# A change to a kernel

A Trainium2 kernel in raw Bass. Each change is traced through the code before it is run; then its result is given, and at the end why.

## The inputs

From the reference program:

~~~python
D_MODEL = 1024
BATCH = 1
SEQ = 1024
DEPTH = 1
CTX_LEN = 256
GRID_W = 64
ROPE_BASE = 10000.0
NORM_EPS = 1e-6
DA_HEADS = 4
DA_QK_DIM = 64
DA_V_DIM = 2 * DA_QK_DIM
DA_WIDTH = DA_HEADS * DA_V_DIM
Q_BLOCK = 128
GLA_HEADS = 4
GLA_K_DIM = 64
GLA_V_DIM = 128
GLA_WIDTH = GLA_HEADS * GLA_V_DIM
GLA_GATE_RANK = 16
GLA_GATE_TAU = 16.0
GLA_CHUNK = 64
MIX_WIDTH = DA_WIDTH + GLA_WIDTH
IN_PROJ_SIZES = (DA_HEADS * 2 * DA_QK_DIM, DA_HEADS * 2 * DA_QK_DIM, DA_WIDTH,
                 GLA_HEADS * GLA_K_DIM, GLA_HEADS * GLA_K_DIM, GLA_WIDTH, GLA_WIDTH,
                 GLA_GATE_RANK, GLA_GATE_RANK)
IN_PROJ_DIM = sum(IN_PROJ_SIZES)
N_GROUPS = 4
EXPERTS_PER_GROUP = 8
N_EXPERTS = N_GROUPS * EXPERTS_PER_GROUP
TOP_K = 2
EXPERT_HIDDEN = 512
DISPATCH_BLOCK = 128
D_RNN = 1024
RNN_BLOCKS = 8
RNN_BLOCK_W = D_RNN // RNN_BLOCKS
CONV_W = 4
LRU_C = 8.0
N_HEADS = 8
QK_NOPE = 128
QK_ROPE = 64
QK_DIM = QK_NOPE + QK_ROPE
V_DIM = 128
Q_LORA = 256
KV_LORA = 256
def setup_inputs(seed=0):
    out = dict(first_inputs(seed))
    for name, value in second_inputs(seed + 1).items():
        if name != "x":
            out[name + "_2"] = value
    return out
def setup_inputs(seed=0):
    import zlib
    import numpy as np
    out = dict(_drawn_inputs(seed))
    spreads = {}
    factors = {'norm_mix_g': 3.309,
     'norm_ffn_g': 3.288,
     'da_lambda': 6.051,
     'da_subln_g': 3.209,
     'gla_gate_b': 2.945,
     'gla_norm_g': 5.729,
     'router_group_b': 8.0,
     'router_expert_b': 4.739,
     'lru_ba_2': 46.541,
     'lru_bx_2': 33.235,
     'q_norm_g_2': 4.217,
     'qk_norm_q_g_2': 3.609,
     'qk_norm_k_g_2': 4.458,
     'router_bg_2': 13.088,
     'router_be_2': 4.722}
    for name, (base, spread) in spreads.items():
        noise = np.random.default_rng([zlib.crc32(name.encode()), seed]).standard_normal(out[name].shape)
        drawn = base * np.exp(spread * noise) if base else spread * noise
        out[name] = jnp.asarray(drawn.astype(out[name].dtype))
    for name, factor in factors.items():
        out[name] = (out[name] * factor).astype(out[name].dtype)
    return out
~~~

## The kernel

This version passes the check below. Parts that the changes do not touch are left out, as marked.

~~~python
from contextlib import ExitStack
from itertools import accumulate
import numpy as np
import concourse.bass as bass
from concourse import mybir
P = 128
F32 = mybir.dt.float32
F32R = mybir.dt.float32r
I32 = mybir.dt.int32
U32 = mybir.dt.uint32
ALU = mybir.AluOpType
ACT = mybir.ActivationFunctionType
AX_X = mybir.AxisListType.X
BANK = 512
D = 1024
KD = D // P
T = 1024
TT = T // P
# ... lines 19 to 21 left out
        self.eng, self.sem, self.n, self.base = eng, sem, 0, 0
    def mark(self, ins):
        ins.then_inc(self.sem, 1)
        self.n += 1
    def settle(self):
        self.eng.wait_ge(self.sem, self.base + self.n)
    def link(self, ins):
        self.mark(ins)
        self.settle()
# ... lines 31 to 34 left out
        self.nc, self.ctx, self.stage_sems = nc, ctx, []
        self.first, self.early = ExitStack(), ExitStack()
    def sem(self, name):
        s = self.nc.alloc_semaphore(name)
        self.stage_sems.append(s)
        return s
# ... lines 41 to 44 left out
    def keep(self, name, shape, dt=F32):
        return self.ctx.enter_context(self.nc.sbuf_tensor(name, shape, dt))
# ... lines 47 to 52 left out
    core.ident = core.keep("ident", [P, P])
    core.eps = core.keep("eps", [P, 1])
    core.ones = core.keep("ones", [P, P])
    core.chunk_incl = core.keep("chunk_incl", [P, P])
    core.chunk_suffix = core.keep("chunk_suffix", [P, P])
    core.before = core.keep("before", [P, P])
    core.causal = core.keep("causal", [P, P])
def column_rows(inp):
    rows = lambda a: a.rearrange("(n p) -> n p", p=P)
    first = [("b_ada", rows(inp["b_ada"][0])[0:2 * KD]), ("norm_mix_g", rows(inp["norm_mix_g"][0])),
             ("c", rows(inp["c"][0])), ("c_ctx", rows(inp["c_ctx"]))]
# ... lines 64 to 103 left out
    turned = core.sem("open_turned")
    half_a, half_v = core.sem("open_half_a"), core.sem("open_half_v")
# ... lines 106 to 118 left out
        sb = lambda name, shape: ctx.enter_context(nc.sbuf_tensor("open_" + name, shape, F32))
        slab = sb("slab", [P, KD, RUN])
        xt = sb("xt", [P, n, D])
        ht = sb("ht", [P, 2, KD, P])
# ... lines 123 to 125 left out
        st = sb("st", [P, n, 4])
        ps = ctx.enter_context(nc.psum_tensor("open_ps", [P, BANKS, BANK], F32))
        ps_c = ctx.enter_context(nc.psum_tensor("open_ps_c", [P, BANK], F32))
# ... lines 129 to 185 left out
                def turn_rows_of(j):
                    total = rows_at[j][1].shape[1]
                    pe.wait_ge(v_loaded[j], 16 * len(rows_at[j][0]))
                    nc.tensor.transpose(ps_v[:, j, 0:total], flat[j][0:total, :], core.ident[0:total, 0:total]) \
                        .then_inc(v_turned, 1)
# ... lines 191 to 249 left out
                def root(i):
                    act.wait_ge(squared, i + 1)
                    nc.scalar.activation(st[:, i, 1:2], st[:, i, 0:1], ACT.Sqrt, scale=1.0 / D,
                                         bias=core.eps[:]).then_inc(root_ready, 1)
# ... lines 254 to 285 left out
                def normalise(i):
                    dve.wait_ge(root_ready, i + 1)
                    ch.link(V.reciprocal(st[:, i, 2:3], st[:, i, 1:2]))
                    V.tensor_scalar(xt[:, i], xt[:, i], st[:, i, 2:3], None, ALU.mult).then_inc(xn_ready, 1)
# ... lines 290 to 347 left out
def pair(core, ctx, name, shape, side="left"):
# ... lines 349 to 357 left out
def keep_running(core, dst, count):
    for _ in range(count):
        core.nc.tensor.matmul(dst, core.ident[:], core.ones[:], start=True, stop=True)
# ... lines 361 to 364 left out
        last = nc.tensor.matmul(dst, a_high, b_high, start=False, stop=(k == len(terms) - 1))
# ... lines 366 to 368 left out
def linear(core, name, h, kc, tokens, w, out, features_first, n_slabs, tail=0, S=512):
# ... lines 370 to 394 left out
        ps = ctx.enter_context(nc.psum_tensor(f"{name}_ps", [P, BUF, BANK], F32))
# ... lines 396 to 541 left out
    S, BUF, PARTS = BANK, 4, 4
# ... lines 543 to 566 left out
    turned, placed = core.sem("inproj_turned"), core.sem("inproj_placed")
# ... lines 568 to 573 left out
        sb = lambda n, sh: ctx.enter_context(nc.sbuf_tensor(f"inproj_{n}", sh, F32))
# ... lines 575 to 580 left out
        ps = ctx.enter_context(nc.psum_tensor("inproj_ps", [P, BUF, BANK], F32))
        ps_r = ctx.enter_context(nc.psum_tensor("inproj_ps_r", [P, BANK], F32))
        ps_t = ctx.enter_context(nc.psum_tensor("inproj_ps_t", [P, 2, BANK], F32))
# ... lines 584 to 756 left out
    core.v1, core.at1 = place_columns(core, "v1", tables[0])
    core.v2, core.at2 = place_columns(core, "v2", tables[1])
    core.mods = core.keep_early("mods", [P, 2, 2 * KD])
    core.mix_scale = core.keep_early("mix_scale", [P, 2, KD])
    core.cond = core.keep_early("cond", [P, KD, LANE])
    core.pick_wide = core.keep_early("pick_wide", [P, P])
    with ExitStack() as ctx:
        n_ctx = inp["ctx"].shape[1] // P
        hT = pair(core, ctx, "h1T", [P, KD, (n_ctx + TT) * P], side="right")
        shift = [core.mods[:, j, 0:KD] for j in range(2)]
        tiles = [(inp["ctx"][0, i * P:(i + 1) * P, :], core.mix_scale[:, 1], shift[1]) for i in range(n_ctx)]
# ... lines 768 to 774 left out
def diff_attention(core, inp, proj, qT, kT, mix, beyond_rows, early):
# ... lines 776 to 781 left out
    with ExitStack() as ctx:
        sb = lambda n, s, d=F32: ctx.enter_context(nc.sbuf_tensor("da_" + n, s, d))
# ... lines 784 to 790 left out
        small_in = core.sem("da_small_in")
# ... lines 792 to 808 left out
        G = len(GROUPS)
        assert G == 3
        TURN_LAG, WEIGH_LAG = 2, 3
        with ExitStack() as c2:
            s2 = lambda n, s, d=F32: c2.enter_context(nc.sbuf_tensor("da_" + n, s, d))
# ... lines 814 to 993 left out
def turn_normed(core, name, o, sums, g, mix):
    nc = core.nc
    H = o.shape[2]
    high, low = mix
    rooted, own = core.sem(f"{name}_rooted"), core.sem(f"{name}_dve")
    scaled, turned = core.sem(f"{name}_scaled"), core.sem(f"{name}_turned")
    high_done, low_done = core.sem(f"{name}_high_done"), core.sem(f"{name}_low_done")
    with ExitStack() as ctx:
        ps = ctx.enter_context(nc.psum_tensor(f"{name}_ps", [P, 3, BANK], F32))
# ... lines 1003 to 1051 left out
        sb = lambda n, s: ctx.enter_context(core.nc.sbuf_tensor("gla_" + n, s, F32, side="right"))
        HK = GLA_H * GLA_K
        self.inp, self.proj, self.low_rank = inp, proj, low_rank
# ... lines 1055 to 1059 left out
        self.small_in = core.sem("gla_small_in")
# ... lines 1061 to 1076 left out
def gated_linear_attention(core, inp, proj, low_rank, mod_rows, right, early, close_early):
# ... lines 1078 to 1083 left out
    with ExitStack() as ctx:
        sb = lambda n, s, d=F32: ctx.enter_context(nc.sbuf_tensor("gla_" + n, s, d))
# ... lines 1086 to 1090 left out
        g = sb("gain", [P, 1])
        gr = sb("gr", [P, TT, HV])
        x_in, small_in = early.x_in, early.small_in
# ... lines 1094 to 1123 left out
        with ExitStack() as c2:
            s2 = lambda n, s, d=F32: c2.enter_context(nc.sbuf_tensor("gla_" + n, s, d))
# ... lines 1126 to 1371 left out
        turned = core.sem("gla_turned")
# ... lines 1373 to 1380 left out
        with ExitStack() as c2:
            s2 = lambda n, s, d=F32: c2.enter_context(nc.sbuf_tensor("gla_" + n, s, d))
# ... lines 1383 to 1386 left out
            ps_c = c2.enter_context(nc.psum_tensor("gla_ps_c", [P, 2, 2, 2, P], F32))
            ps_o = c2.enter_context(nc.psum_tensor("gla_ps_o", [P, 2, 2, BANK], F32))
            ps_t = c2.enter_context(nc.psum_tensor("gla_ps_t", [P, 2, BANK], F32))
# ... lines 1390 to 1392 left out
            with nc.Block(no_gpsimd_drain=True) as block:
                @block.tensor
                def _(pe):
# ... lines 1396 to 1427 left out
                    def turn(n):
# ... lines 1429 to 1488 left out
                def _(act):
                    nc.scalar.activation(gr[:], gr[:], ACT.Silu).then_inc(silu_done, 1)
                    def root(n):
                        act.wait_ge(o_done, n + 1)
                        if n >= 1:
                            act.wait_ge(squared, n * GLA_H)
                        for h in range(GLA_H):
                            nc.scalar.activation(junk[:, h], head(n, h), ACT.Square, accum_out=st[:, n, 0, h:h + 1]).then_inc(squared, 1)
                        act.wait_ge(squared, (n + 1) * GLA_H)
                        nc.scalar.activation(st[:, n, 1], st[:, n, 0], ACT.Sqrt, scale=1.0 / GLA_V, bias=core.eps[:]) \
                            .then_inc(rooted, 1)
                    def take_high(n):
                        act.wait_ge(turned, n + 1)
# ... lines 1502 to 1519 left out
    def __init__(self, core, ctx, name, G, rt, side="left"):
        sb = lambda n, s, d=F32: ctx.enter_context(core.nc.sbuf_tensor(f"{name}_{n}", s, d, side=side))
        self.G, self.E = G, rt.E
        self.lg = sb("lg", [P, TT, G + rt.E])
# ... lines 1524 to 1526 left out
        self.first, self.beyond = sb("first", [P, rt.E]), sb("beyond", [P, rt.E])
        self.gp = sb("gp", [P, TT, 8])
# ... lines 1529 to 1535 left out
        self.both = sb("both", [P, TT, rt.E])
        self.earlier = sb("earlier", [P, TT + 1, rt.E])
# ... lines 1538 to 1549 left out
class SplitWeights:
    RB, EACH = 3, 2
    def __init__(self, core, name, w):
        self.core, self.name = core, name
# ... lines 1554 to 1558 left out
    def place_raw(self, ctx, side="left"):
        self.raw = ctx.enter_context(self.core.nc.sbuf_tensor(f"{self.name}_raw", [P, self.RB, D], F32, side=side))
    def place(self, ctx, upto, side="left"):
# ... lines 1562 to 1571 left out
        self.core.nc.scalar.copy(self.high[k // self.EACH][:, k % self.EACH], self.raw[:, k % self.RB]).then_inc(self.high_done, 1)
    def split_low(self, dve, k):
# ... lines 1574 to 1580 stand in the diff
    XB, HB = 3, 2
    x_in = [core.sem(f"{name}_x_in{b}") for b in range(XB)]
    small_in = core.sem(f"{name}_small_in")
    gain_in = core.sem(f"{name}_gain_in")
    late_in = core.sem(f"{name}_late_in")
    w_split = weights.split
    done = core.sem(f"{name}_done")
# ... lines 1588 to 1595 stand in the diff
    stored = [core.sem(f"{name}_stored{b}") for b in range(XB)]
    h_stored = [core.sem(f"{name}_h_stored{b}") for b in range(HB)]
    high, low = hT
    with ExitStack() as ctx:
        sb = lambda n, s, d=F32: ctx.enter_context(nc.sbuf_tensor(f"{name}_{n}", s, d))
        if weights.raw is None:
            weights.place_raw(ctx)
        weights.place(ctx, KD)
        raw, w_h, w_l = weights.raw, Joined(weights.high, weights.EACH), Joined(weights.low, weights.EACH)
        xt, yt, ht = sb("x", [P, XB, D]), sb("y", [P, XB, D]), sb("h", [P, HB, D])
# ... lines 1606 to 1611 stand in the diff
            gain_vector, gain = gain[0], sb("gain", [P, D])[:]
        ps = ctx.enter_context(nc.psum_tensor(f"{name}_ps", [P, 2, 2 * BANK], F32))
        ps_t = ctx.enter_context(nc.psum_tensor(f"{name}_ps_t", [P, 2 * BANK], F32))
        ps_l = ctx.enter_context(nc.psum_tensor(f"{name}_ps_l", [P, 2, BANK], F32))
        halves = [slice(h * BANK, (h + 1) * BANK) for h in range(2)]
        with nc.Block(no_gpsimd_drain=True) as block:
            @block.sync
            def _(sp):
                for k in range(weights.asked, KD):
                    weights.load(sp, k)
                for i in range(XB):
                    sp.dma_start(xt[:, i], x[i * P:(i + 1) * P, :]).then_inc(x_in[i], 16)
                for tile, row in late:
# ... lines 1625 to 1634 stand in the diff
            @block.tensor
            def _(pe):
# ... lines 1637 to 1640 left out
                def product_part(i, h, k):
                    for n, (a, b) in enumerate(terms(i, h, k)):
# ... lines 1643 to 1665 stand in the diff
                    keep_running(core, ps[:, 0, 0:P], 14)
                for k in range(KD):
                    pe.wait_ge(w_split, k + 1)
                    for i in range(2):
                        for h in range(2):
# ... lines 1671 to 1694 stand in the diff
                    weights.split_high(act, k)
                def root(i):
                    act.wait_ge(added, i + 1)
                    if i >= 1:
                        act.wait_ge(summed, i)
                    nc.scalar.activation(sq, yt[:, i % XB], ACT.Square, accum_out=st[:, i, 0:1]).then_inc(summed, 1)
                    act.wait_ge(summed, i + 1)
                    nc.scalar.activation(st[:, i, 1:2], st[:, i, 0:1], ACT.Sqrt, scale=1.0 / D, bias=core.eps[:]) \
                        .then_inc(rooted, 1)
                def keep(i):
# ... lines 1705 to 1722 stand in the diff
                for k in range(weights.ready, KD):
                    weights.split_low(dve, k)
                ch = Chain(dve, own)
                wide = lambda a: a.rearrange("p (q k) -> p q k", k=KD)
                def add_up(i):
                    b = i % XB
                    dve.wait_ge(done, i + 1)
                    dve.wait_ge(x_in[b], 16 * (i // XB + 1))
# ... lines 1731 to 1736 stand in the diff
                        y = yt[:, b]
                    V.tensor_tensor(yt[:, b], y, xt[:, b], ALU.add).then_inc(added, 1)
                def normalise(i):
                    b = i % HB
                    dve.wait_ge(rooted, i + 1)
# ... lines 1742 to 1748 stand in the diff
                    scaled = V.scalar_tensor_tensor(h, wide(yt[:, i % XB]), st[:, i, 2:3], wide(gain), ALU.mult, ALU.mult)
                    if shift is None:
                        scaled.then_inc(h_ready, 1)
# ... lines 1752 to 1769 stand in the diff
                    ch.link(V.max(q.gm[:, i], q.gp[:, i]))
                    ch.link(V.max_index(q.gi[:, i], q.gm[:, i], q.gp[:, i]))
                    ch.link(V.tensor_copy(q.gif[:, i:i + 1], q.gi[:, i, 0:1]))
                    ch.link(V.tensor_scalar(q.gsel[:, i], q.idx[:, 0:G], q.gif[:, i:i + 1], None, ALU.is_equal))
                    dve.wait_ge(logits_read, i + 1)
                    ch.link(V.tensor_tensor(q.prod[:], lg[:, i, G:GE].rearrange("p (g e) -> p g e", e=EPG),
                                            q.gsel[:, i].unsqueeze(2).broadcast_to([P, G, EPG]), ALU.mult))
                    ch.link(V.reduce_sum(q.ein[:, i], q.prod[:].rearrange("p g e -> p e g"), AX_X))
                    ch.link(V.max(q.em[:, i], q.ein[:, i]))
                    ch.link(V.max_index(q.ei[:, i], q.em[:, i], q.ein[:, i]))
                    ch.link(V.tensor_copy(q.eif[:, i], q.ei[:, i, 0:2]))
                    ch.link(V.scalar_tensor_tensor(q.eif[:, i], q.gif[:, i:i + 1].broadcast_to([P, 2]), float(EPG), q.eif[:, i],
                                                   ALU.mult, ALU.add))
                    ch.link(V.tensor_tensor(q.picks[:, i], q.idx[:, 0:q.E].unsqueeze(1).broadcast_to([P, 2, q.E]),
                                            q.eif[:, i].unsqueeze(2).broadcast_to([P, 2, q.E]), ALU.is_equal))
                    ch.link(V.tensor_tensor(q.both[:, i], q.picks[:, i, 0], q.picks[:, i, 1], ALU.add))
                    ch.link(V.tensor_tensor(q.earlier[:, i + 1], q.earlier[:, i], q.both[:, i], ALU.add))
# ... lines 1787 to 1812 stand in the diff
                choice.number(nc, rt).then_inc(numbered, 1)
                for i in range(TT):
                    b = i % XB
                    pool.wait_ge(added, i + 1)
                    pool.dma_start(out[i * P:(i + 1) * P, :], yt[:, b]).then_inc(stored[b], 16)
                    pool.wait_ge(h_ready, i + 1)
                    pool.dma_start(rows_out[i * P:(i + 1) * P, :], ht[:, i % HB]).then_inc(h_stored[i % HB], 16)
                for b in range(XB):
                    pool.wait_ge(stored[b], 16 * len(range(b, TT, XB)))
                for b in range(HB):
                    pool.wait_ge(h_stored[b], 16 * len(range(b, TT, HB)))
# ... lines 1824 to 1833 left out
        self.over = beyond_blocks(slots)
        self.steps = -(-(T - slots) // P)
# ... lines 1836 to 1843 left out
def route(core, name, choice, rt, weights):
# ... lines 1845 to 1847 left out
    G, lg = choice.G, choice.lg
# ... lines 1849 to 1854 left out
    with ExitStack() as ctx:
        sb = lambda n, s, d=F32: ctx.enter_context(nc.sbuf_tensor(f"{name}_{n}", s, d))
        idx, tok, own_row, thr = choice.idx, choice.tok, choice.own_row, choice.thr
        first, beyond = choice.first, choice.beyond
        gm, em = choice.gm, choice.em
        picks, both, earlier = choice.picks, choice.both, choice.earlier
        absent, tokf = sb("absent", [P, NB]), sb("tokf", [P, NB])
        gx = sb("gx", [P, TT, G])
# ... lines 1863 to 1876 left out
        bcmp = sb("bcmp", [1, OVER, E])
        bef = sb("bef", [1, OVER])
        ps_r = ctx.enter_context(nc.psum_tensor(f"{name}_ps_r", [P, TT, E], F32))
        ps_c = ctx.enter_context(nc.psum_tensor(f"{name}_ps_c", [P, BANK], F32))
        ps_t = ctx.enter_context(nc.psum_tensor(f"{name}_ps_t", [P, BANK], F32))
        with nc.Block(no_gpsimd_drain=True) as block:
            @block.sync
            def _(sp):
                weights.load_first(sp)
            @block.gpsimd
# ... lines 1887 to 1889 left out
            def _(pe):
                flat = lambda a: a.rearrange("p t e -> p (t e)")
                nc.tensor.matmul(flat(ps_r[:]), core.before[:], flat(both[:]), start=True, stop=False)
# ... lines 1893 to 1898 stand in the diff
                    last = nc.tensor.matmul(ps_t[:, 0:NE], hot_s[:, n, :], hot_b[:, n, :], start=(n == 0),
# ... lines 1900 to 1908 left out
            def _(dve):
                ch = Chain(dve, own)
                V = nc.vector
                wide = lambda a, n: a.unsqueeze(2).broadcast_to([P, TT, n])
                wide2 = lambda a: a.unsqueeze(2).broadcast_to([P, TT // 2, 2 * NE])
                V.tensor_tensor(gx[:], lg[:, :, 0:G], wide(gm[:, :, 0], G), ALU.subtract).then_inc(shifted, 1)
# ... lines 1915 to 2000 left out
        last = {i % self.RAW: part for i, part in enumerate(self.order)}
# ... lines 2002 to 2046 left out
def expert_lanes(core, name, rt, xn_rows, weights, tables, F, gate, y_rows, ahead):
    nc = core.nc
    KF = F // P
# ... lines 2050 to 2053 left out
    sem = lambda n: core.sem(f"{name}_{n}")
# ... lines 2055 to 2057 left out
    gu_done, silu_done, h_ready = sem("gu_done"), sem("silu_done"), sem("h_ready")
# ... lines 2059 to 2064 left out
    over_h_ready, over_h_turned, over_hT_ready, over_y_done = (sem(f"over_{n}") for n in ("h_ready", "h_turned", "hT_ready", "y_done"))
# ... lines 2066 to 2069 left out
    with ExitStack() as ctx:
        sb = lambda n, s, d=F32: ctx.enter_context(nc.sbuf_tensor(f"{name}_{n}", s, d))
# ... lines 2072 to 2076 left out
        hT = sb("hT", [P, KF, P])
# ... lines 2078 to 2315 left out
def pairs_to_output(core, name, rt, xn_rows, weights, tables, F, y_rows, x_rows, out):
    nc = core.nc
    KF = F // P
# ... lines 2319 to 2331 left out
    h_ready = core.sem(f"{name}_h_ready")
# ... lines 2333 to 2341 left out
    over_h_ready, over_h_turned, over_hT_ready, over_y_done = (core.sem(f"{name}_over_{n}") for n in ("h_ready", "h_turned", "hT_ready", "y_done"))
# ... lines 2343 to 2349 left out
    with ExitStack() as ctx:
        sb = lambda n, s, d=F32: ctx.enter_context(nc.sbuf_tensor(f"{name}_{n}", s, d))
# ... lines 2352 to 2357 left out
        hT = sb("hT", [P, KF, P])
# ... lines 2359 to 2370 left out
        with nc.Block(no_gpsimd_drain=True) as block:
# ... lines 2372 to 2619 left out
            def _(dve):
# ... lines 2621 to 2633 left out
                def copy_h(half, par):
# ... lines 2635 to 2637 left out
                    nc.vector.tensor_copy(hT[:].rearrange("p k t -> p (k t)"), ps_h[:, 0:KF * P]).then_inc(hT_ready, 1)
# ... lines 2639 to 2644 left out
                for counter in (xT_ready[1], y_copied[1], h_ready, hT_ready):
                    dve.sem_inc(counter, 1)
# ... lines 2647 to 2667 left out
                def over_half(j):
# ... lines 2669 to 2676 left out
                    nc.vector.tensor_copy(hT[:].rearrange("p k t -> p (k t)"), ps_h[:, 0:KF * P]).then_inc(over_hT_ready, 1)
# ... lines 2678 to 2683 left out
                for i in range(TT):
                    for z, (added, rest) in enumerate(((first_added, xt[:, i]), (second_added, out_row(i)))):
# ... lines 2686 to 2688 left out
                        nc.vector.scalar_tensor_tensor(out_row(i), y_row(i, z), rt.weight[:, i, z:z + 1], rest, ALU.mult, ALU.add) \
                            .then_inc(added, 1)
def used_blocks(eng, rt):
    return eng.value_load(rt.used[0:1, 0:1], min_val=0, max_val=rt.over)
def in_groups(eng, rt, used, body):
    with eng.Fori(0, rt.over // BEYOND_EACH) as group:
# ... lines 2695 to 2697 left out
def ffn1(core, inp, mix, right, mod_rows, x1, xn, y, x3, s):
    nc = core.nc
    with ExitStack() as ctx:
        core.ctx_keep = lambda n, s, d: ctx.enter_context(nc.sbuf_tensor(n, s, d))
        rt = Routing(core, "rt1", inp["expert_w_gate"].shape[1], SLOTS1)
        router = [inp[n][0] for n in ("router_group_w", "router_expert_w", "router_group_b", "router_expert_b")]
        G = router[0].shape[1]
        F = inp["expert_w_gate"].shape[3]
        weights = [inp[n][0] for n in ("expert_w_gate", "expert_w_up", "expert_w_down")]
        with ExitStack() as c2:
            choice = Choice(core, c2, "pick1", G, rt)
            ctx_rows = ExitStack()
            ffn_rows = ctx_rows.enter_context(nc.sbuf_tensor("ffn_rows", [P, 2, D], F32))
# ... lines 2711 to 2717 stand in the diff
            ring = LaneWeights(core, c2, ctx_ahead, "exp1", rt.first_over, *weights)
            ahead = SumAhead(core, ring.lent, inp, x1, inp["w_in_2"][0][:, LATENT])
            route(core, "route1", choice, rt, ring)
            expert_lanes(core, "exp1", rt, xn, ring, weights, F, core.gate_rows[:, 1], y, ahead)
        with ExitStack() as c2:
            uT = pair(core, c2, "u1T", [P, KD, T])
            combine_norms(core, inp, rt, y, x1, core.gate_rows, x3, uT, ahead, s["c_rows"])
# ... lines 2725 to 2729 left out
class SumAhead:
    FIRST = 3
# ... lines 2732 to 2747 left out
def combine_norms(core, inp, rt, y_rows, x, r, out, uT, ahead, c_rows):
    nc = core.nc
    YB, XB, IB = 3, 3, ahead.FIRST
# ... lines 2751 to 2768 left out
    h_ready = core.sem("cn_h_ready")
    turned = core.sem("cn_turned")
    high_done = core.sem("cn_high_done")
    low_done = core.sem("cn_low_done")
    stored = [core.sem(f"cn_stored{b}") for b in range(XB)]
    high, low = uT
    with ExitStack() as ctx:
        sb = lambda n, s: ctx.enter_context(nc.sbuf_tensor(f"cn_{n}", s, F32))
# ... lines 2777 to 2779 left out
        xt, r, x3, h = ahead.xt, r, sb("x3", [P, XB, D]), sb("h", [P, 2, D])
        st = sb("st", [P, TT, 6])
        ps = ctx.enter_context(nc.psum_tensor("cn_ps", [P, 2, 2 * BANK], F32))
        ps_c = ctx.enter_context(nc.psum_tensor("cn_ps_c", [P, 2, 2, BANK], F32))
        with nc.Block(no_gpsimd_drain=True) as block:
# ... lines 2785 to 2814 left out
            def _(act):
# ... lines 2816 to 2831 left out
                def root(i, x, ready, at, summed, done):
                    act.wait_ge(ready, i + 1)
                    if i >= 2:
                        act.wait_ge(turned, i - 1)
                    nc.scalar.activation(h[:, i % 2], x, ACT.Square, accum_out=st[:, i, at:at + 1]) \
                        .then_inc(summed, 1)
                    act.wait_ge(summed, i + 1)
                    nc.scalar.activation(st[:, i, at + 1:at + 2], st[:, i, at:at + 1], ACT.Sqrt, scale=1.0 / D,
                                         bias=core.eps[:]).then_inc(done, 1)
# ... lines 2841 to 2869 left out
            def _(dve):
                ch = Chain(dve, own)
                V = nc.vector
                def add_up(i):
                    rr, w = r[:, i % 2], rt.weight
                    if i < IB:
                        dve.wait_ge(ahead.x_first, 16)
                    else:
                        dve.wait_ge(x_in[i % IB], 16 * (i // IB))
                    dve.wait_ge(y_in[i % YB], 32 * (i // YB + 1))
                    V.scalar_tensor_tensor(rr, y[i % YB][0][:], w[:, i, 0:1], xt[:, i % IB], ALU.mult, ALU.add).then_inc(first_added, 1)
                    dve.wait_ge(first_added, i + 1)
                    V.scalar_tensor_tensor(rr, y[i % YB][1][:], w[:, i, 1:2], rr, ALU.mult, ALU.add).then_inc(x2_ready, 1)
                def normalise(i):
                    dve.wait_ge(rooted, i + 1)
                    if i >= XB:
                        dve.wait_ge(stored[i % XB], 16 * (i // XB))
                    ch.link(V.reciprocal(st[:, i, 2:3], st[:, i, 1:2]))
                    V.scalar_tensor_tensor(x3[:, i % XB], r[:, i % 2], st[:, i, 2:3], g_final, ALU.mult, ALU.mult) \
                        .then_inc(x3_ready, 1)
# ... lines 2890 to 2930 left out
            def _(pe):
                def turn(i):
# ... lines 2933 to 2961 left out
def recurrent_branch(core, inp, uT, hg, gate_cols, gT):
# ... lines 2963 to 2990 left out
    with ExitStack() as ctx:
# ... lines 2992 to 3007 left out
        with nc.Block(no_gpsimd_drain=True) as block:
# ... lines 3009 to 3125 left out
            def _(dve):
# ... lines 3127 to 3155 left out
                for c in range(ALL):
                    if c + 1 < ALL:
                        split_slab(c + 1)
                    if c < KD:
# ... lines 3160 to 3164 left out
                        for j in range(1, CONV):
                            ins = V.scalar_tensor_tensor(xc[:, b], xp[b][:, j:j + T], tap(j), xc[:, b], ALU.mult, ALU.add)
# ... lines 3167 to 3189 left out
def mla_front(core, inp, c_rows, qnT, knT, qrT, krT, vt, rq):
    nc = core.nc
    H, C = MLA_H, 256
    SCALE = QK ** -0.5
# ... lines 3194 to 3500 left out
def mla_attention(core, name, qnT, knT, qrT, krT, v, rq, o_pair, next_slab):
    nc = core.nc
    LAG, HELD = 4, 4
    H = MLA_H
# ... lines 3505 to 3517 left out
    with ExitStack() as ctx:
# ... lines 3519 to 3527 left out
        with nc.Block(no_gpsimd_drain=True) as block:
# ... lines 3529 to 3596 left out
            def _(act):
                def exponential(n):
# ... lines 3599 to 3604 left out
                    nc.scalar.activation(p[:, b, 0:(qt + 1) * P], ps[:, n % 2, 0:(qt + 1) * P], ACT.Exp,
                                         bias=st[:, b, 1:2], scale=rq[:, qt, h:h + 1], accum_out=ls[:, b, 0:1]) \
# ... lines 3607 to 3678 left out
def merged_product(core, name, oT, first_slab, aT, gT, mT, next_weights):
# ... lines 3680 to 3686 left out
    done = core.sem(f"{name}_done")
    ga_done, gb_done = core.sem(f"{name}_ga_done"), core.sem(f"{name}_gb_done")
    a_gated, b_gated = core.sem(f"{name}_a_gated"), core.sem(f"{name}_b_gated")
    added = core.sem(f"{name}_added")
    high_done, merged = core.sem(f"{name}_high_done"), core.sem(f"{name}_merged")
    o_h, o_l = oT
    with ExitStack() as ctx:
# ... lines 3694 to 3699 left out
        with nc.Block(no_gpsimd_drain=True) as block:
# ... lines 3701 to 3743 left out
            def _(act):
                def split(c):
                    act.wait_ge(w_in, 16 * (c + 1))
                    if c >= BUF:
                        act.wait_ge(done, c - BUF + 1)
# ... lines 3749 to 3756 left out
                for c in range(KD):
                    if c + 1 < KD:
                        gates(c + 1)
                    act.wait_ge(added, c + 1)
                    nc.scalar.copy(mT[0][:, c], a[:, c % BUF]).then_inc(high_done, 1)
# ... lines 3762 to 3773 left out
            def _(dve):
# ... lines 3775 to 3779 left out
                for c in range(KD):
                    b = c % BUF
                    dve.wait_ge(gb_done, c + 1)
                    dve.wait_ge(done, c + 1)
# ... lines 3784 to 3786 left out
                    V.tensor_tensor(a[:, b], a[:, b], gb[:, b], ALU.add).then_inc(added, 1)
                    dve.wait_ge(high_done, c + 1)
                    low_part(nc, mT[1][:, c], a[:, b], mT[0][:, c]).then_inc(merged, 1)
# ... lines 3790 to 3798 left out
def mixer2(core, inp, x3, s, x4, xn, router, new_choice, rt):
    nc = core.nc
    with ExitStack() as ctx:
# ... lines 3802 to 3814 left out
        mT = pair(core, ctx, "mergedT", [P, KD, T])
        weights = SplitWeights(core, "out2", inp["w_out_2"][0])
        weights.place_raw(ctx)
        weights.place(ctx, 2)
# ... lines 3819 to 3825 stand in the diff
    nc = core.nc
    with ExitStack() as ctx:
        core.ctx_keep = lambda n, s, d: ctx.enter_context(nc.sbuf_tensor(n, s, d))
        rt = Routing(core, "rt2", inp["exp_w1_2"].shape[1], P // 2)
        router = [inp[n][0] for n in ("router_wg_2", "router_we_2", "router_bg_2", "router_be_2")]
        G = router[0].shape[1]
        F = inp["exp_w1_2"].shape[3]
        weights = [inp[n][0] for n in ("exp_w1_2", "exp_w3_2", "exp_w2_2")]
        with ExitStack() as c2:
            choice = mixer2(core, inp, x3, s, x4, xn, router, lambda: Choice(core, c2, "pick2", G, rt, "right"), rt)
            pairs = PairWeights(core, c2, "exp2", *weights)
            route(core, "route2", choice, rt, pairs)
            pairs_to_output(core, "exp2", rt, xn, pairs, weights, F, y, x4, out)
# ... lines 3839 to 3847 left out
def program(nc, inp, out):
# ... lines 3849 to 3851 left out
    with ExitStack() as ctx:
# ... lines 3853 to 3855 left out
        mod_rows = scratch("mod_rows", (4, D))
# ... lines 3857 to 3872 left out
        x1, x3, x4 = (scratch(f"x{i}", (T, D)) for i in (1, 3, 4))
# ... lines 3874 to 3896 left out
~~~

## The check

Each version is built for the chip and then run in the instruction-level simulator with its race detector on. The run must end, and the outputs must be finite and agree with the reference within bounds. A version can fail by a data race, a semaphore race, a deadlock, NaN or inf, wrong values, a read of memory that it has not written, or a refusal by the build. The simulator fills memory that was never written with NaN and refuses most reads of bytes that still belong to an earlier tile.

## Change 1, to the kernel above

~~~diff
--- before.py
+++ after.py
@@ -1574,7 +1574,7 @@
         dve.wait_ge(self.high_done, k + 1)
         high, low = (t[k // self.EACH][:, k % self.EACH] for t in (self.high, self.low))
         low_part(self.core.nc, low, self.raw[:, k % self.RB], high).then_inc(self.split, 1)
-def residual_norm(core, name, hT, weights, x, gate, out, gain, shift, rows_out, router, choice, rt, late=()):
+def residual_norm(core, name, hT, weights, x, gate, out, gain, shift, columns, rows_out, router, choice, rt, late=()):
     nc = core.nc
     wg, we, bg, be = router
     G, GE = wg.shape[1], wg.shape[1] + we.shape[1]
@@ -1588,8 +1588,10 @@
     own = core.sem(f"{name}_dve")
     added = core.sem(f"{name}_added")
     summed, rooted = core.sem(f"{name}_summed"), core.sem(f"{name}_rooted")
-    h_ready, turned = core.sem(f"{name}_h_ready"), core.sem(f"{name}_turned")
-    half_a, half_v = core.sem(f"{name}_half_a"), core.sem(f"{name}_half_v")
+    h_ready, turned, kept = core.sem(f"{name}_h_ready"), core.sem(f"{name}_turned"), core.sem(f"{name}_kept")
+    columns_in, wr_scaled = core.sem(f"{name}_columns_in"), core.sem(f"{name}_wr_scaled")
+    shift_weighed, shift_done = core.sem(f"{name}_shift_weighed"), core.sem(f"{name}_shift_done")
+    shift_taken = core.sem(f"{name}_shift_taken")
     logits_done, logits_read = core.sem(f"{name}_logits_done"), core.sem(f"{name}_logits_read")
     numbered = core.sem(f"{name}_numbered")
     lg = choice.lg
@@ -1606,6 +1608,8 @@
         sq, turn = raw[:, 0], raw[:, 1:3].rearrange("p b (k t) -> p b k t", t=P)
         st = sb("st", [P, TT, 3])
         wr, bias = sb("wr", [P, KD, GE]), sb("bias", [P, GE])
+        wr_gain, column = sb("wr_gain", [P, KD, GE]), sb("column", [P, len(columns), KD])
+        of_shift = sb("of_shift", [P, GE])
         if isinstance(gain, bass.AP):
             gain_vector = None
         else:
@@ -1625,10 +1629,13 @@
                     sp.dma_start(tile, row.partition_broadcast(P)).then_inc(late_in, 16)
                 if gain_vector is not None:
                     sp.dma_start(gain, gain_vector.partition_broadcast(P)).then_inc(gain_in, 16)
-                sp.dma_start(wr[:, :, 0:G], wg.rearrange("(p k) n -> p k n", p=P)).then_inc(small_in, 16)
-                sp.dma_start(wr[:, :, G:GE], we.rearrange("(p k) n -> p k n", p=P)).then_inc(small_in, 16)
+                sp.dma_start(wr[:, :, 0:G], wg.rearrange("(k p) n -> p k n", p=P)).then_inc(small_in, 16)
+                sp.dma_start(wr[:, :, G:GE], we.rearrange("(k p) n -> p k n", p=P)).then_inc(small_in, 16)
                 sp.dma_start(bias[:, 0:G], bg.partition_broadcast(P)).then_inc(small_in, 16)
                 sp.dma_start(bias[:, G:GE], be.partition_broadcast(P)).then_inc(small_in, 16)
+                for c, vector in enumerate(columns):
+                    sp.dma_start(column[:, c], vector.rearrange("(k p) -> p k", p=P),
+                                 allow_slow_non_contiguous=True).then_inc(columns_in, 16)
                 for i in range(XB, TT):
                     sp.wait_ge(added, i - XB + 1)
                     sp.dma_start(xt[:, i % XB], x[i * P:(i + 1) * P, :]).then_inc(x_in[i % XB], 16)
@@ -1643,23 +1650,25 @@
                         last = nc.tensor.matmul(ps[:, i % 2, halves[h]], a, b, start=(k == 0 and n == 0),
                                                 stop=(k == KD - 1 and n == 2))
                     return last
+                steps = [(h, k) for h in range(2) for k in range(KD)]
+                def product_steps(i, first, behind):
+                    for h, k in steps[first:behind]:
+                        last = product_part(i, h, k)
+                    if behind == len(steps):
+                        last.then_inc(done, 1)
                 def turn_rows_of(i):
-                    pe.wait_ge(h_ready, i + 1)
+                    pe.wait_ge(added, i + 1)
                     if i >= 1:
-                        pe.wait_ge(half_a, i)
-                        pe.wait_ge(half_v, i)
+                        pe.wait_ge(kept, i)
                     for k in range(KD):
-                        last = nc.tensor.transpose(ps_t[:, k * P:(k + 1) * P], ht[:, i % HB, k * P:(k + 1) * P], core.ident[:])
+                        last = nc.tensor.transpose(ps_t[:, k * P:(k + 1) * P], yt[:, i % XB, k * P:(k + 1) * P], core.ident[:])
                     last.then_inc(turned, 1)
                 def logits(i):
-                    pe.wait_ge(half_a, i + 1)
-                    pe.wait_ge(half_v, i + 1)
-                    if i == 0:
-                        pe.wait_ge(small_in, 64)
+                    pe.wait_ge(kept, i + 1)
                     if i >= 2:
                         pe.wait_ge(logits_read, i - 1)
                     for k in range(KD):
-                        last = nc.tensor.matmul(ps_l[:, i % 2, 0:GE], turn[:, i % 2, k, :], wr[:, k, :],
+                        last = nc.tensor.matmul(ps_l[:, i % 2, 0:GE], turn[:, i % 2, k, :], wr_gain[:, k, :],
                                                 start=(k == 0), stop=(k == KD - 1))
                     last.then_inc(logits_done, 1)
                 if weights.ready == 0:
@@ -1671,24 +1680,37 @@
                             last = product_part(i, h, k)
                         if k == KD - 1:
                             last.then_inc(done, 1)
+                pe.wait_ge(wr_scaled, 1)
+                if shift is not None:
+                    pe.wait_ge(shift_weighed, 1)
+                    nc.tensor.matmul(ps_l[:, 1, 0:GE], core.ones[:], of_shift[:], start=True, stop=True).then_inc(shift_done, 1)
                 for i in range(2, TT):
                     pe.wait_ge(added, i - 1)
-                    for k in range(KD):
-                        product_part(i, 0, k)
+                    if i == 2:
+                        product_steps(i, 0, 6)
+                        turn_rows_of(0)
+                        product_steps(i, 6, 10)
+                        if shift is not None:
+                            pe.wait_ge(shift_taken, 1)
+                        logits(0)
+                        product_steps(i, 10, 14)
+                        turn_rows_of(1)
+                        product_steps(i, 14, 16)
+                        continue
                     if i == 3:
-                        turn_rows_of(1)
-                        logits(0)
-                    if i == 4:
+                        product_steps(i, 0, 2)
                         logits(1)
-                    if i >= 4:
-                        logits(i - 2)
-                    for k in range(KD):
-                        last = product_part(i, 1, k)
-                    last.then_inc(done, 1)
-                    turn_rows_of(0 if i == 2 else i - 1)
-                logits(TT - 2)
+                    product_steps(i, 2 if i == 3 else 0, 6)
+                    turn_rows_of(i - 1)
+                    product_steps(i, 6, 10)
+                    logits(i - 1)
+                    product_steps(i, 10, 16)
+                pe.wait_ge(added, TT - 1)
+                keep_running(core, ps[:, 0, 0:P], 8 if gate is not None else 3)
                 turn_rows_of(TT - 1)
+                keep_running(core, ps[:, 0, 0:P], 4)
                 logits(TT - 1)
+                keep_running(core, ps[:, 0, 0:P], 12)
             @block.scalar
             def _(act):
                 for k in range(weights.ready, KD):
@@ -1705,18 +1727,16 @@
                     act.wait_ge(turned, i + 1)
                     if i >= 2:
                         act.wait_ge(logits_done, i - 1)
-                    nc.scalar.copy(turn[:, i % 2, 0:4].rearrange("p k t -> p (k t)"), ps_t[:, 0:BANK]).then_inc(half_a, 1)
+                    nc.scalar.copy(turn[:, i % 2].rearrange("p k t -> p (k t)"), ps_t[:]).then_inc(kept, 1)
                 act.wait_ge(w_split, KD)
-                for i in range(TT):
-                    if i == 2:
-                        keep(0)
-                    if i == 3:
-                        keep(1)
-                    if i >= 3:
-                        keep(i - 1)
+                root(0)
+                root(1)
+                keep(0)
+                keep(1)
+                for i in range(2, TT):
                     root(i)
-                keep(TT - 1)
-                act.wait_ge(half_a, TT)
+                    keep(i)
+                act.wait_ge(kept, TT)
             @block.vector
             def _(dve):
                 V = nc.vector
@@ -1731,6 +1751,7 @@
                     if i >= XB:
                         dve.wait_ge(stored[b], 16 * (i // XB))
                         dve.wait_ge(h_ready, i - XB + 1)
+                        dve.wait_ge(turned, i - XB + 1)
                     y = ps[:, i % 2]
                     if gate is not None:
                         ch.link(V.tensor_tensor(yt[:, b], y, gate, ALU.mult))
@@ -1742,7 +1763,6 @@
                     if i == 0 and gain_vector is not None:
                         dve.wait_ge(gain_in, 16)
                     if i >= HB:
-                        dve.wait_ge(turned, i - HB + 1)
                         dve.wait_ge(h_stored[b], 16 * (i // HB))
                     ch.link(V.reciprocal(st[:, i, 2:3], st[:, i, 1:2]))
                     h = feature_major(ht[:, b])
@@ -1752,18 +1772,27 @@
                     else:
                         ch.link(scaled)
                         V.tensor_tensor(h, h, wide(shift), ALU.add).then_inc(h_ready, 1)
-                def keep(i):
-                    dve.wait_ge(turned, i + 1)
-                    if i >= 2:
-                        dve.wait_ge(logits_done, i - 1)
-                    V.tensor_copy(turn[:, i % 2, 4:].rearrange("p k t -> p (k t)"), ps_t[:, BANK:]).then_inc(half_v, 1)
+                def weigh_columns():
+                    dve.wait_ge(small_in, 64)
+                    dve.wait_ge(columns_in, 16 * len(columns))
+                    over = lambda c: column[:, c].unsqueeze(2).broadcast_to([P, KD, GE])
+                    ch.link(V.tensor_tensor(wr_gain[:], wr[:], over(0), ALU.mult))
+                    if shift is not None:
+                        ch.link(V.tensor_tensor(wr[:], wr[:], over(1), ALU.mult))
+                        V.reduce_sum(of_shift[:], wr[:].rearrange("p k e -> p e k"), AX_X).then_inc(shift_weighed, 1)
+                    dve.sem_inc(wr_scaled, 1)
+                def take_shift():
+                    dve.wait_ge(shift_done, 1)
+                    V.tensor_tensor(bias[:], ps_l[:, 1, 0:GE], bias[:], ALU.add).then_inc(shift_taken, 1)
+                    dve.wait_ge(shift_taken, 1)
                 def read(i):
                     dve.wait_ge(logits_done, i + 1)
                     if i == 0:
-                        dve.wait_ge(small_in, 64)
                         dve.wait_ge(numbered, 1)
-                    ch.mark(V.tensor_tensor(choice.gp[:, i, 0:G], ps_l[:, i % 2, 0:G], bias[:, 0:G], ALU.add))
-                    V.tensor_tensor(lg[:, i], ps_l[:, i % 2, 0:GE], bias[:], ALU.add).then_inc(logits_read, 1)
+                    ch.mark(V.scalar_tensor_tensor(choice.gp[:, i, 0:G], ps_l[:, i % 2, 0:G], st[:, i, 2:3], bias[:, 0:G],
+                                                   ALU.mult, ALU.add))
+                    V.scalar_tensor_tensor(lg[:, i], ps_l[:, i % 2, 0:GE], st[:, i, 2:3], bias[:], ALU.mult, ALU.add) \
+                        .then_inc(logits_read, 1)
                 def choose(i):
                     q = choice
                     ch.settle()
@@ -1787,26 +1816,24 @@
                 if late:
                     dve.wait_ge(late_in, 16 * len(late))
                 dve.wait_ge(w_split, KD)
-                for i in range(TT):
-                    if i == 3:
-                        keep(1)
-                    if i >= 3:
-                        for j in {3: (0,), 4: (1, 2)}.get(i, (i - 2,)):
-                            read(j)
-                            choose(j)
+                weigh_columns()
+                add_up(0)
+                add_up(1)
+                if shift is not None:
+                    take_shift()
+                normalise(0)
+                normalise(1)
+                read(0)
+                choose(0)
+                for i in range(2, TT):
                     add_up(i)
                     if i == 2:
-                        keep(0)
-                    if i >= 3:
-                        keep(i - 1)
+                        read(1)
+                        choose(1)
                     normalise(i)
-                read(TT - 2)
-                keep(TT - 1)
-                choose(TT - 2)
-                read(TT - 1)
-                choose(TT - 1)
+                    read(i)
+                    choose(i)
                 dve.wait_ge(logits_read, TT)
-                dve.wait_ge(half_v, TT)
                 ch.settle()
             @block.gpsimd
             def _(pool):
@@ -1893,6 +1920,7 @@
                 nc.tensor.matmul(flat(ps_r[:]), core.ones[:], flat(earlier[:, 0:TT]), start=False, stop=True)
                 last = nc.tensor.matmul(ps_c[:, 0:E], core.ones[:], earlier[:, TT], start=True, stop=True)
                 last.then_inc(ranks_done, 1)
+                keep_running(core, ps_c[:, P:2 * P], 24)
                 for n in range(2 * TT):
                     if n % TT == 0:
                         pe.wait_ge(hot_ready, n // TT + 1)
@@ -2711,7 +2739,7 @@
             late = [(core.gate_rows[:, 0], mod_rows[0]), (core.gate_rows[:, 1], mod_rows[1]),
                     (ffn_rows[:, 1], mod_rows[2]), (ffn_rows[:, 0], mod_rows[3])]
             residual_norm(core, "outproj", mix, SplitWeights(core, "outproj", inp["w_out"][0]), inp["x"][0], core.gate_rows[:, 0], x1,
-                          ffn_rows[:, 0], ffn_rows[:, 1], xn, router, choice, rt, late=late)
+                          ffn_rows[:, 0], ffn_rows[:, 1], (mod_rows[3], mod_rows[2]), xn, router, choice, rt, late=late)
             ctx_rows.close()
             right.close()
             ctx_ahead = ExitStack()
@@ -3819,7 +3847,7 @@
         merged_product(core, "mout", o_pair, first_slab, s["aT"], s["gT"], mT, weights)
         raw.close()
         choice = new_choice()
-        residual_norm(core, "out2", mT, weights, x3, None, x4, [inp["norm2_g_2"][0]], None, xn, router, choice, rt)
+        residual_norm(core, "out2", mT, weights, x3, None, x4, [inp["norm2_g_2"][0]], None, (inp["norm2_g_2"][0],), xn, router, choice, rt)
     core.end_stage()
     return choice
 def second_block(core, inp, x3, s, x4, xn, y, out):
~~~

### Trace

**Step 1. The hunks.**
- `residual_norm` gains the argument `columns`.
- Semaphores `half_a`, `half_v` go; `kept`, `columns_in`, `wr_scaled`, `shift_weighed`, `shift_done`, `shift_taken` come.
- New tiles `wr_gain` [P,8,GE], `column` [P,len(columns),8], `of_shift` [P,GE]; in `outproj` GE = 4+32 = 36.
- `wr` is loaded as `(k p)` instead of `(p k)`; `column[:, c]` is loaded as `(k p) -> p k`.
- PE: `turn_rows_of` transposes `yt` on `added`/`kept`; `logits` reads `wr_gain`; a ones matmul writes `ps_l[:, 1]`; new order; `keep_running` into `ps[:, 0, 0:P]`.
- ACT: `keep` copies both banks of `ps_t`; new order.
- DVE: the `turned` wait moves to `add_up`; DVE `keep` goes; `weigh_columns`, `take_shift` come; `read` scales by `st[:, i, 2:3]`; new order.
- `route`: `keep_running` into `ps_c[:, P:2 * P]`.
- Two callers pass `columns`.

**Step 2. Does the algebra and layout hold?** The old logits were (y·r·gain + shift)·W + b. The new ones are r·(y·(gain⊙W)) + (shift·W + b), r being the per-token `st[:, i, 2:3]`; `ps_l` holds tokens on partitions. The old `ht` was written through `feature_major`; `yt` is in natural order, so block k, partition p is feature k·128+p, which matches `(k p)` for both `wr` and `column`. In `late`, `ffn_rows[:, 0]` (gain) is `mod_rows[3]` and `ffn_rows[:, 1]` (shift) is `mod_rows[2]`; `columns` is `(mod_rows[3], mod_rows[2])`, so `over(0)` is gain and `over(1)` is shift. `wide` views a row as `(q k)` in natural feature order, so the gain row is natural. `of_shift` sums over k and the ones matmul over p. The formulas agree.

**Step 3. `weigh_columns`.** It waits `small_in` 64 (four DMAs) and `columns_in` 32 or 16, the full counts. `wr_gain` is linked before `wr` is overwritten in place, and that write is linked before `reduce_sum`. `dve.sem_inc(wr_scaled, 1)` is a sequencer increment; the Trainium skill, "PSUM — Partial Sum Buffer", warns that such an increment does not signal completion. Does PE read `wr_gain` too early? `ch.link` is `mark` plus `settle`, so DVE has waited for the `wr_gain` write before the increment. `of_shift` is covered separately by `pe.wait_ge(shift_weighed, 1)`, attached to the reduce.

**Step 4. `ps_l[:, 1]` and `bias`.** The shift matmul writes bank 1; `take_shift` reads it after `shift_done`. The next PE write there is `logits(1)`, after `pe.wait_ge(shift_taken, 1)` at i = 2. `read(0)` reads `bias` after `dve.wait_ge(shift_taken, 1)`. Without a shift, the `small_in` wait in `weigh_columns` precedes every `read`. `logits(i)` waits `logits_read` ≥ i−1, which is attached to the second read of `read(i−2)`; the first read (`ch.mark`) is earlier on the strict FIFO DVE queue and is settled in `choose(i−2)`. This pairing is unchanged.

**Step 5. Deadlock, by hand.** PE order: products 0,1; P2[0:6], turn0, P2[6:10], logits0, P2[10:14], turn1, P2[14:16] (done=3); i=3: P3[0:2], logits1, P3[2:6], turn2, logits2, done=4; i=7: turn6, logits6, done=8; turn7, logits7.
- DVE: weigh, add0, add1, take_shift, norm0, norm1, read0, add2, read1, norm2, read2, add3, ...
- ACT: root0, root1, keep0, keep1, root2, keep2, ...
- turn0 needs added 1; keep0 follows root1 (added 2, add1 needs only done 2); logits0 needs kept 1. read0 follows. turn1 needs added 2, kept 1. add2 needs done 3, given without DVE after take_shift.
- logits1 needs kept 2 (keep1, turned 2). turn2 needs added 3: add2 follows read0 only. keep2 follows root2 and needs logits_done 1. logits2 needs logits_read 1.
- Middle, i=5: PE needs added 4, then turn4 needs added 5. add4 follows read3 (logits3 in trip 4) and needs done 5, stored[1] 16, h_ready 2, turned 2. All come earlier.
- Last: turn7 needs added 8; add7 follows read6 and done 8. No cycle.

Counts: turned, kept, logits_done, logits_read each reach 8; done is incremented once per tile, since `behind == 16` occurs once per trip.

**Step 6. `yt`, `ht`, `turn`, `ps_t`.** `add_up(i)` overwrites slot i%3; the new PE reader of tile i−3 is covered by `turned` ≥ i−2. `ht` has lost its PE reader, so the removed `turned` wait guards nothing. `ps_t` is rewritten after `kept` ≥ i and read after `turned` ≥ i+1. `turn[:, i % 2]` is overwritten after `logits_done` ≥ i−1. `turn` is `raw[:, 1:3]` viewed [P,2,8,128]: 1024 columns per slot, equal to `ps_t` [P,1024]. The Trainium skill, "ScalarE: Activation LUTs", allows a PSUM free size up to 4K. `act.wait_ge(w_split, KD)` precedes the reuse of `raw`.

**Step 7. `sq` across root0 and root1.** `root(1)` waits `summed` ≥ 1 before rewriting `sq`; closed by that line. `read(i)` reads `st[:, i, 2:3]`, written by the linked reciprocal of `normalise(i)`; norm0, norm1 precede read0, read1, and norm(i) precedes read(i).

**Step 8. Warm-up matmuls into `ps[:, 0, 0:P]`.** Slot 0 last holds tile 6, read by add6. `pe.wait_ge(added, TT - 1)` = 7 waits for add6. Slot 1 (tile 7) lies in banks 2–3, apart from bank 0. Transposes inside open groups use other banks (`ps` 4, `ps_t` 2, `ps_l` 2 = 8).

**Step 9. The warm-up in `route`.** `ps_c` is [P, BANK] fp32, one 2 KiB bank. The matmul into `ps_c[:, 0:E]` carries `last.then_inc(ranks_done, 1)`; directly after it, with no wait, 24 matmuls write `ps_c[:, 128:256]` on all 128 partitions. `ranks_done` is the signal that releases the consumers of `ps_r` and `ps_c`, and only VectorE or ScalarE can read PSUM. The reader of `ps_c[:, 0:E]` stands in lines left out (1915 onward). The printed PE lines show no wait between the increment and the 24 writes, so no semaphore puts that read before them, and `ranks_done` fires before they finish. The Trainium skill, "PSUM — Partial Sum Buffer", states that two engines on one bank × quadrant collide even at disjoint columns. Could the reader be later than the warm-ups? Only by waiting on a signal after the `hot_ready` matmuls, while `hot_ready` itself is produced from the ranks and counts; the increment placed on the `ps_c` matmul marks it as the release. The 24 fp32 matmuls run for microseconds, exactly over the window in which the counts are read. The data in columns 0:32 survive, as `start=True` clears only bits.

**Step 10. Weighing.** The values, counts and waits in `residual_norm` close line by line. The strided `column` DMA carries `allow_slow_non_contiguous=True`; growth in SBUF is about 1.3 KiB per partition in `outproj` and about 2.6 KiB in `out2`, and the total cannot be formed. The open fault is step 9: PE writes into the bank of `ps_c` unordered against the read released by `ranks_done`. The forecast is a PSUM bank conflict reported as a data race in `route1`, with the reservation that the reading line is not printed.

Verdict before the run: it fails with a data race (chance of passing: 42 in 100).

### Result

The version failed with a data race.

~~~text
PsumBankConflict: PSUM bank conflict (core 0): DVE READ(route1_ps_c) and the earlier PE WRITE(route1_ps_c) both use PSUM bank 1, partitions 0-31, and nothing orders them: the earlier instruction is PE instruction #3671 and engine DVE is only synchronized with PE instructions through #3661.
Prior Instruction I-7930 :  PE Matmult out=[dt.float32@route1_ps_c_set+128:[[512, 128], [1, 128]]] in=[dt.float32@ones_set:[[128, 128], [1, 128]], dt.float32@ident_set:[[128, 128], [1, 128]]] start_tensor_calc=True stop_tensor_calc=True tile_size=(128, 128) tile_position=(0, 0) 
Current Instruction I-7975 : DVE TensorCopy out=[dt.float32@route1_cnt_set:[[192, 128], [1, 32]]] in=[dt.float32@route1_ps_c_set:[[512, 128], [1, 32]]]  update:S[route1_dve]++1
~~~

## Trying a fix

Step 9 found it: PE instruction #3671 is a warm-up matmul at `route1_ps_c` column 128, and the DVE TensorCopy into `route1_cnt`, ordered only through #3661, reads columns 0 to 31 of bank 1. The warm-ups need a bank without an early reader; `ps_t` is filled only after `hot_ready`.

~~~diff
--- before.py
+++ after.py
@@ -1921,5 +1921,5 @@
                 last = nc.tensor.matmul(ps_c[:, 0:E], core.ones[:], earlier[:, TT], start=True, stop=True)
                 last.then_inc(ranks_done, 1)
-                keep_running(core, ps_c[:, P:2 * P], 24)
+                keep_running(core, ps_t[:, P:2 * P], 24)
                 for n in range(2 * TT):
                     if n % TT == 0:
~~~

`ps_t` is a tile of one whole bank, so the 24 writes leave `ps_c` and `ps_r` alone. The later products of the same engine follow in queue order and open with `start=(n == 0)`, so their sums are unaffected. A reader of `ps_t` likely waits for those products. The left-out lines could hold another early use, and the second block, with its `out2` and `route2`, has not yet been reached by the check. Chance of passing: 88 in 100.

The patched version passed the check.

The run confirms that warm-ups in `ps_t` pass in both blocks, simulator only, not on a chip. The patch cures the fault: all 24 matmuls stay, and they leave the bank that VectorE reads while they may be running. No wait is added and no part of the change is given up. That `ps_t` has no early reader rested partly on left-out lines; the race detector found none.

## Why change 1 failed

The rule is the one that step 9 cites: two engines on one bank × quadrant collide even at disjoint columns. Before the change the printed lines show no write to `ps_c` after the increment of `ranks_done`: they go on to the `hot_ready` wait and matmuls into `ps_t`; lines 1900 to 1908 are left out. The page cited in step 9 also speaks for the chip: an overlap in time raises `PSUM_COLLISION` (status 1004), and colliding reads mostly return wrong data (not run here).

The trace in hindsight. Step 9 decided it. It rested on left-out lines for the reader of `ps_c[:, 0:E]` and inferred its release by `ranks_done`; the message settles that the reader is a DVE copy into `route1_cnt` which nothing orders against the warm-ups. Its duration, "run for microseconds", was an estimate that no run measured. Step 2 relied on the unprinted `feature_major`, and step 10 left the SBUF total open. The patched version differs from the failing one only in `route`, so both doubts close for the simulator. The trace named no second fault.

To carry over. When filler matmuls are added after the instruction whose semaphore releases a PSUM reader, check which bank and which 32-partition quadrants they write, not which columns. They need a bank × quadrant that no other engine touches in that window, a wait that puts the read before them, or a place ahead of the instruction that carries the increment.
